# A change to a kernel

A Trainium2 kernel in raw Bass. Each change is traced through the code before it is run; then its result is given, and at the end why.

## The inputs

From the reference program:

~~~python
D_MODEL = 1024
BATCH = 1
SEQ = 512
DEPTH = 1
CHUNK = 64
Q_BLOCK = 128
N_HEADS = 8
HEAD_DIM = 64
ATTN_WIDTH = N_HEADS * 2 * HEAD_DIM
POOL_WINDOWS = (2, 4, 8, 16)
POOL_GROUP = 128
N_POOL_GROUPS = len(POOL_WINDOWS)
POOL_WIDTH = N_POOL_GROUPS * POOL_GROUP
IN_WIDTH = 3 * ATTN_WIDTH + POOL_WIDTH
N_BRANCHES = 2
N_BUCKETS = 32
MAX_DISTANCE = 128
MEM_LEN = 256
X_HEADS = 4
X_HEAD_DIM = D_MODEL // X_HEADS
N_EXPERTS = 32
TOP_K = 4
D_FF = D_MODEL
SWIGLU_ALPHA = 1.702
SWIGLU_LIMIT = 7.0
MOE_BLOCK = 128
EPS = 1e-6
kernel_name = "hybrid_diffattn_pool_moe_chunk_causal"
_drawn_inputs = setup_inputs
def setup_inputs(seed: int = 0) -> dict:
    key = jax.random.key(seed)
    ks = iter(jax.random.split(key, 40))
    L = DEPTH
    f32 = jnp.float32
    def nrm(shape, scale):
        return jax.random.normal(next(ks), shape, f32) * scale
    def gain(shape):
        return 1.0 + nrm(shape, 0.05)
    return {
        "x": nrm((BATCH, SEQ, D_MODEL), 1.0),
        "mem": nrm((BATCH, MEM_LEN, D_MODEL), 1.0),
        "norm_mix_g": gain((L, D_MODEL)),
        "w_in": nrm((L, D_MODEL, IN_WIDTH), D_MODEL ** -0.5),
        "lambda_q1": nrm((L, HEAD_DIM), 0.1),
        "lambda_k1": nrm((L, HEAD_DIM), 0.1),
        "lambda_q2": nrm((L, HEAD_DIM), 0.1),
        "lambda_k2": nrm((L, HEAD_DIM), 0.1),
        "rel_bias": nrm((N_BUCKETS, N_HEADS), 0.5),
        "subln_g": gain((L, 2 * HEAD_DIM)),
        "w_attn_up": nrm((L, ATTN_WIDTH, D_MODEL), ATTN_WIDTH ** -0.5),
        "pool_mix": nrm((L, N_POOL_GROUPS, POOL_GROUP, POOL_GROUP), POOL_GROUP ** -0.5),
        "pool_scale": 1.0 + nrm((L, POOL_WIDTH), 0.1),
        "w_pool_up": nrm((L, POOL_WIDTH, D_MODEL), POOL_WIDTH ** -0.5),
        "w_gate": nrm((L, D_MODEL, N_BRANCHES * D_MODEL), D_MODEL ** -0.5),
        "b_gate": nrm((L, N_BRANCHES * D_MODEL), 0.1),
        "w_out": nrm((L, D_MODEL, D_MODEL), D_MODEL ** -0.5),
        "norm_x_g": gain((L, D_MODEL)),
        "norm_mem_g": gain((L, D_MODEL)),
        "w_xq": nrm((L, D_MODEL, D_MODEL), D_MODEL ** -0.5),
        "w_xkv": nrm((L, D_MODEL, 2 * D_MODEL), D_MODEL ** -0.5),
        "w_xo": nrm((L, D_MODEL, D_MODEL), D_MODEL ** -0.5),
        "norm_ffn_g": gain((L, D_MODEL)),
        "w_router": nrm((L, D_MODEL, N_EXPERTS), D_MODEL ** -0.5),
        "b_router": nrm((L, N_EXPERTS), 0.01),
        "w_gu": nrm((L, N_EXPERTS, D_MODEL, 2 * D_FF), D_MODEL ** -0.5),
        "b_gu": nrm((L, N_EXPERTS, 2 * D_FF), 0.01),
        "w_down": nrm((L, N_EXPERTS, D_FF, D_MODEL), D_FF ** -0.5),
        "b_down": nrm((L, N_EXPERTS, D_MODEL), 0.01),
        "final_norm_g": gain((D_MODEL,)),
    }
def setup_inputs(seed=0):
    import zlib
    import numpy as np
    out = dict(_drawn_inputs(seed))
    spreads = {}
    factors = {'norm_x_g': 4.396, 'b_gu': 8.0, 'b_down': 8.0}
    for name, (base, spread) in spreads.items():
        noise = np.random.default_rng([zlib.crc32(name.encode()), seed]).standard_normal(out[name].shape)
        drawn = base * np.exp(spread * noise) if base else spread * noise
        out[name] = __import__('jax').numpy.asarray(drawn.astype(out[name].dtype))
    for name, factor in factors.items():
        out[name] = (out[name] * factor).astype(out[name].dtype)
    return out
~~~

## The kernel

This version passes the check below. Parts that the changes do not touch are left out, as marked.

~~~python
import math
from contextlib import ExitStack
import concourse.bass as bass
from concourse import mybir
from concourse.alu_op_type import AluOpType as ALU
F32 = mybir.dt.float32
F32R = mybir.dt.float32r
BF16 = mybir.dt.bfloat16
I32 = mybir.dt.int32
U32 = mybir.dt.uint32
ACT = mybir.ActivationFunctionType
AX = mybir.AxisListType
P = 128
D = 1024
KT = D // P
T = 512
TT = T // P
# ... lines 18 to 20 left out
PAD = 16
# ... lines 22 to 24 left out
E = 32
TOPK = 4
CAP = 96
EXTRA = T * TOPK // CAP
BLOCKS = E + EXTRA + 1
# ... lines 30 to 35 left out
RING = 4
# ... lines 37 to 64 left out
CHUNKS, DENSE_UNITS = plan_chunks()
# ... lines 66 to 84 left out
    at = 0
# ... lines 86 to 90 left out
def build(nc, A, out):
    with ExitStack() as ctx:
        def at(name, kb, shape, dt=F32):
            return nc.alloc_sbuf_tensor_at(name, shape, dt, offset=SB0 + int(kb * KB))
# ... lines 95 to 103 left out
        def sem(name):
            return ctx.enter_context(nc.semaphore(name))
# ... lines 106 to 129 left out
        X = at("X", 160, [P, TT, D])
# ... lines 131 to 145 left out
        zeros = at("zeros", 200, [P, D])
        junk_mem = at("junk_mem", 200, [P, D])
        junk_x = at("junk_x", 200, [P, D])
        qxT = at("qxT", 176, [P, KT, T])
        pT = at("pT", 192, [P, 2, 2, T])
# ... lines 151 to 161 left out
        sig = at("sig", 112, [CAP, D])
        lin = at("lin", 116, [CAP, D])
        hid = at("hid", 120, [CAP, D])
# ... lines 165 to 171 stand in the diff
        ones = small("ones", [P, P], BF16)
        lower = small("lower", [P, P], BF16)
        vecT = small("vecT", [P, 53])
# ... lines 175 to 189 left out
            late[0] += (size + 31) // 32 * 32
            return nc.alloc_sbuf_tensor_at(name, shape, dt, offset=SB0 + here)
        sel_gu = at("sel_gu", 182, [3 * E, CAP], BF16)
# ... lines 193 to 203 stand in the diff
        top8 = later("top8", [P, TT, 8])
        topi = later("topi", [P, TT, 8], U32)
        topif = later("topif", [P, TT, TOPK])
        hot = later("hot", [P, TT, TOPK, E])
# ... lines 208 to 212 left out
        base = later("base", [P, E])
        chosenb = later("chosenb", [P, TT, E], BF16)
        nth = later("nth", [P, TT, E])
        logitT = at("logitT", 202, [E, T])
        assert late[0] <= 204 * KB
        late[0] = 192 * KB
        picked = later("picked", [P, TT, TOPK, E])
        destf = later("destf", [P, TT * TOPK])
# ... lines 221 to 227 stand in the diff
        iota_s = at("iota_s", 150, [P, CAP])
        first_sel = at("first_sel", 140, [P, 2, TT, CAP])
        brt = at("brt", 149, [P, E])
        esum = at("esum", 149.25, [P, 2, TT])
        biasrep = at("biasrep", 152, [P, HEADS, RELW])
        vecs = at("vecs", 144, [53, P])
        lamrow = at("lamrow", 145, [P, 4, HD])
        lamjunk = at("lamjunk", 146.5, [P, 2, HD])
        relrow = at("relrow", 147, [P, E, HEADS])
# ... lines 237 to 245 stand in the diff
        act_emptied, dve_emptied = sem("act_emptied"), sem("dve_emptied")
        x_in = [sem(f"x_in{t}") for t in range(TT)]
        vecs_in, lam_in, rel_in, first_in, poolw_in, mem_in, x_again, wr_in = (
            sem(n) for n in ("vecs_in", "lam_in", "rel_in", "first_in", "poolw_in", "mem_in", "x_again", "wr_in"))
        gains_in, braw_in = sem("gains_in"), sem("braw_in")
        const_step, const_ready = sem("const_step"), sem("const_ready")
        chain = sem("chain")
        vec_ps, vec_ready = sem("vec_ps"), sem("vec_ready")
        sq_done, norm_ready, turned, turn_hi, turn_lo = (
            sem(n) for n in ("sq_done", "norm_ready", "turned", "turn_hi", "turn_lo"))
        lam_dots, lam_exp = sem("lam_dots"), sem("lam_exp")
        biasrep_ready, biasrep_out = sem("biasrep_ready"), sem("biasrep_out")
        bias_in, bias_masked = sem("bias_in"), sem("bias_masked")
        pool_ready, pool_ps, mix_ready, mix_hi, mix_lo = (
            sem(n) for n in ("pool_ready", "pool_ps", "mix_ready", "mix_hi", "mix_lo"))
        logits_ps, z_ready, neg_ready, exp_ready, w_ready, wT_ps, wT_ready, av_ps, av_read, asq_ready = (
            sem(n) for n in ("logits_ps", "z_ready", "neg_ready", "exp_ready", "w_ready", "wT_ps", "wT_ready",
                             "av_ps", "av_read", "asq_ready"))
        a_normed, aT_ps, aT_hi, aT_lo = (sem(n) for n in ("a_normed", "aT_ps", "aT_hi", "aT_lo"))
        merged_f, merged_h, merged_l = sem("merged_f"), sem("merged_h"), sem("merged_l")
        xl_ps, xneg, xexp, xp_ready, xpT_ps, xpT_ready, xo_ps, xo_hi, xo_lo = (
            sem(n) for n in ("xl_ps", "xneg", "xexp", "xp_ready", "xpT_ps", "xpT_ready", "xo_ps", "xo_hi", "xo_lo"))
        bias3_ready, hf_ready, hf_stored, hfT_ps, hfT_ready = (
            sem(n) for n in ("bias3_ready", "hf_ready", "hf_stored", "hfT_ps", "hfT_ready"))
        rl_ps, top_sub, top_exp, chosen_ready, rank_ps, count_ps, dest_ready, ctl_ready = (
            sem(n) for n in ("rl_ps", "top_sub", "top_exp", "chosen_ready", "rank_ps", "count_ps", "dest_ready",
                             "ctl_ready"))
        table_zeroed, table_filled, table_in = sem("table_zeroed"), sem("table_filled"), sem("table_in")
        late_const = sem("late_const")
        out_first, xo_first = sem("out_first"), sem("xo_first")
        rlT_ps, rlT_ready = sem("rlT_ps"), sem("rlT_ready")
        first_sel_ready, first_ps, first_ready = sem("first_sel_ready"), sem("first_ps"), sem("first_ready")
        zeros_ready = sem("zeros_ready")
        idx_copied, gathered, x_turned, x_hi, x_ready = (
            sem(n) for n in ("idx_copied", "gathered", "x_turned", "x_hi", "x_ready"))
        sel_gu_ready, sel_dn_ready, gu_biased, dn_biased = (
            sem(n) for n in ("sel_gu_ready", "sel_dn_ready", "gu_biased", "dn_biased"))
# ... lines 283 to 289 stand in the diff
        NORM_X, NORM_MEM, NORM_HX, NORM_FFN, NORM_OUT = range(5)
        SQ_BEFORE = {NORM_X: 0, NORM_MEM: TT, NORM_HX: TT + 2, NORM_FFN: 2 * TT + 2}
        W = {"q": (A["w_in"][0], 0), "k": (A["w_in"][0], D), "v": (A["w_in"][0], 2 * D), "u": (A["w_in"][0], 3 * D),
# ... lines 293 to 296 left out
        MAIN, TAIL = DENSE_UNITS - 4, DENSE_UNITS
# ... lines 298 to 304 left out
        def _(sp):
            for t in range(TT):
                sp.dma_start(x_raw[:, t, :], A["x"][0, t * P:(t + 1) * P, :]).then_inc(x_in[t], 16)
            sp.wait_ge(vecs_in, 16 * len(VEC_ROWS))
            def dense_unit(u):
                ch, half = UNITS[u]
                w, col = W[ch.name]
                if u >= RING:
                    sp.wait_ge(lo_done, u - RING + 1)
                src = w[half * 512:half * 512 + 512, col + ch.c * 512:col + ch.c * 512 + 512]
                dst = raw[:, u % RING, :].rearrange("p (k n) -> p k n", k=4)
                sp.dma_start(dst, src.rearrange("(k p) n -> p k n", p=P)).then_inc(raw_landed[u % RING], 16)
            for u in range(DENSE_UNITS):
                dense_unit(u)
            def gate_up_unit(e, k, m, lo_value=None):
                src = A["w_gu"][0][bass.ds(e, 1), k * P:(k + 1) * P, :].rearrange("a p n -> p (a n)")
                if lo_value is not None:
                    sp.wait_ge(lo_done, lo_value)
                sp.dma_start(raws[m % RAWS], src).then_inc(raw_landed[m % RAWS], 16)
            def down_unit(e, j, m, lo_value):
                src = A["w_down"][0][bass.ds(e, 1), 2 * j * P:(2 * j + 2) * P, :].rearrange(
                    "a (k p) n -> p (a k) n", p=P)
                sp.wait_ge(lo_done, lo_value)
# ... lines 328 to 331 left out
            sp.wait_ge(bias3_ready, 1)
# ... lines 333 to 336 left out
            with sp.Fori(1, E) as i:
                for k in range(KT):
                    gate_up_unit(i, k, k + 8, 12 * i + MAIN + k - RAWS + 1)
                for j in range(4):
                    down_unit(i - 1, j, j + 16, 12 * i + MAIN + 8 + j - RAWS + 1)
            for j in range(4):
                down_unit(E - 1, j, j + 8, 12 * E + MAIN + j - RAWS + 1)
            sp.wait_ge(ctl_ready, 1)
            n_over = sp.value_load(ctl[0:1, EXTRA:EXTRA + 1], min_val=0, max_val=EXTRA)
            with sp.If(n_over > 0):
                with sp.Fori(0, n_over) as n:
                    e = sp.value_load(ctl[0:1, bass.ds(n, 1)], min_val=0, max_val=E - 1)
                    for k in range(KT):
# ... lines 350 to 355 stand in the diff
            sp.wait_ge(out_stored, 16 * TT)
        @block.gpsimd
        def _(pool):
            g = nc.gpsimd
            g.memset(ones[:, :], 1.0).then_inc(const_step, 1)
            g.memset(ident[:, :], 0.0).then_inc(const_step, 1)
            pool.wait_ge(const_step, 2)
            g.affine_select(out=ident[:, :], in_=ident[:, :], compare_op=ALU.not_equal, fill=1.0, base=0,
                            pattern=[[-1, P]], channel_multiplier=1).then_inc(const_ready, 1)
            g.affine_select(out=lower[:, :], in_=ones[:, :], compare_op=ALU.is_gt, fill=0.0, base=0,
                            pattern=[[1, P]], channel_multiplier=-1).then_inc(const_ready, 1)
            pool.dma_start(relrow[:, :, :].rearrange("p b h -> p (b h)"), A["rel_bias"].rearrange(
                "(a b) h -> a (b h)", a=1).broadcast_to([P, E * HEADS])).then_inc(rel_in, 16)
            for n, name in enumerate(("lambda_q1", "lambda_k1", "lambda_q2", "lambda_k2")):
                pool.dma_start(lamrow[:, n, :], A[name][0:1, :].broadcast_to([P, HD])).then_inc(lam_in, 16)
            pool.dma_start(first16[:, :, :].rearrange("p g t -> p (g t)"), A["first_means"].broadcast_to([P, 4 * PAD])
# ... lines 372 to 382 left out
            for h in range(HEADS):
                if h >= 2:
                    pool.wait_ge(z_ready, 2 * TT * (h - 1))
                src = bass.AP(tensor=bias_rows.tensor, offset=h * P * RELW + P - 1, ap=[[RELW - 1, P], [1, T]])
                pool.dma_start(relbias[:, h % 2, :], src).then_inc(bias_in, 16)
                pool.wait_ge(bias_in, 16 * (h + 1))
                g.memset(relbias[0:CHUNK, h % 2, T - CHUNK:T], NEG).then_inc(bias_masked, 1)
            pool.wait_ge(av_ps, STEPS)
            g.memset(zeros[:, :], 0.0).then_inc(zeros_ready, 1)
# ... lines 392 to 396 left out
            pool.dma_start(X[:, :, :], A["x"][0].rearrange("(t p) d -> p t d", p=P)).then_inc(x_again, 16)
# ... lines 398 to 401 left out
            pool.wait_ge(xo_ps, 2 * XH)
            pool.dma_start(gain_ffn[:, :], A["norm_ffn_g"][0:1, :].broadcast_to([P, D])).then_inc(gains_in, 16)
            pool.dma_start(gain_out[:, :], A["final_norm_g"].rearrange("(a d) -> a d", a=1).broadcast_to([P, D])
# ... lines 405 to 418 stand in the diff
                   allow_small_or_imprecise_dtypes=True).then_inc(late_const, 1)
            g.memset(pick[:, :], 1.0).then_inc(const_step, 1)
            for n in range(3):
                pool.wait_ge(const_step, 4 + n)
# ... lines 423 to 433 stand in the diff
                                     in_offset=bass.IndirectOffsetOnAxis(ap=idx_cur[:, :], axis=0)
                                     ).then_inc(gathered, 16)
            def select(sel, e, ready, biased=None, used=None):
                pool.wait_ge(const_step, 7)
# ... lines 438 to 443 stand in the diff
                                     in_offset=bass.IndirectOffsetOnAxis(ap=first_idx[:, e:e + 1], axis=0)
                                     ).then_inc(gathered, 16)
            select(sel_gu, 0, sel_gu_ready)
            select(sel_dn, 0, sel_dn_ready)
            pool.wait_ge(hf_stored, 16 * TT)
            gather_first(0)
            pool.wait_ge(x_turned, 1)
# ... lines 451 to 470 stand in the diff
                with pool.Fori(E, n_over + E) as n:
                    e = pool.value_load(ctl[0:1, bass.ds(n - E, 1)], min_val=0, max_val=E - 1)
# ... lines 473 to 485 stand in the diff
            prepared = [0]
            def prep(u):
                act.wait_ge(raw_landed[u % RING], landed(u))
                if u >= RING:
                    act.wait_ge(unit_used, u - RING + 1)
                s.activation(whi[:, u % RING, :], raw[:, u % RING, :], ACT.Copy).then_inc(hi_done, 1)
# ... lines 492 to 500 left out
            def turn_evac(turn, base, hi, gcol):
                for k in range(KT):
                    act.wait_ge(turned, KT * turn + k + 1)
                    s.activation(hi[:, k, :], ps[:, (base + k) % 8, :], ACT.Copy, scale=vecT[:, gcol + k:gcol + k + 1]
                                 ).then_inc(turn_hi, 1)
            def read_chunk(ch, tile, last=4, extra=None, held_back=0):
# ... lines 507 to 509 left out
                for i in range(last):
                    ins = tile(i, ps[:, ch.bank + i, :])
                ins.then_inc(act_emptied, 1)
# ... lines 513 to 537 left out
            for it in range(STEPS + 4):
# ... lines 539 to 546 left out
                if 0 <= st < STEPS:
# ... lines 548 to 551 left out
                    s.activation(wtsT[:, st % 2, 0:kb, :], ps[:, 4 + st % 2, 0:kb * P].rearrange(
                        "p (k q) -> p k q", k=kb), ACT.Copy).then_inc(wT_ready, 1)
# ... lines 554 to 559 left out
                    s.activation(asq[:, :], qa[:, h, qt * P:(qt + 1) * P], ACT.Square,
                                 accum_out=ssa[:, TT * h + qt:TT * h + qt + 1]).then_inc(asq_ready, 1)
            for h in range(HEADS):
# ... lines 563 to 570 stand in the diff
            bg = vec_column("b_gate")
            for ch in OF["g0"]:
                read_chunk(ch, lambda i, b: s.activation(
                    branch[:, 4 * ch.c + i, :], b, ACT.Sigmoid, bias=vecT[:, bg + 4 * ch.c + i:bg + 4 * ch.c + i + 1]))
            for ch in OF["ya"]:
# ... lines 576 to 582 stand in the diff
                    gate1[:, 4 * ch.c + i, :], b, ACT.Sigmoid,
                    bias=vecT[:, bg + 8 + 4 * ch.c + i:bg + 8 + 4 * ch.c + i + 1]))
            gate1_evac(OF["g1"][0])
            mg = vec_column("norm_mem_g")
            for k in range(KT):
                act.wait_ge(turned, KT + k // 2 * 2 + 2)
                s.activation(mThi[:, k, :], ps[:, OF["mt"][0].bank + k // 2, k % 2 * MEM:(k % 2 + 1) * MEM], ACT.Copy,
                             scale=vecT[:, mg + k:mg + k + 1]).then_inc(turn_hi, 1)
# ... lines 591 to 594 left out
            for k in range(KT):
                act.wait_ge(merged_f, k + 1)
                s.activation(mergedhi[:, k, :], branch[:, k, :], ACT.Copy).then_inc(merged_h, 1)
            for ch in OF["xk"]:
                read_chunk(ch, lambda i, b: s.activation(kxT[:, 4 * ch.c + i, :], b[:, 0:MEM], ACT.Copy),
# ... lines 600 to 612 left out
            def cross_out(h):
                for j in range(2):
                    act.wait_ge(xo_ps, 2 * h + j + 1)
                    s.activation(oThi[:, 2 * h + j, :], ps[:, 4 + j, :], ACT.Copy).then_inc(xo_hi, 1)
            for it in range(XH * TT + 1):
# ... lines 618 to 622 left out
                if 0 <= st < XH * TT:
# ... lines 624 to 627 left out
                    s.activation(pT[:, h % 2, :, qt * P:(qt + 1) * P], ps[:, 2 + st % 2, 0:MEM].rearrange(
                        "p (k q) -> p k q", k=2), ACT.Copy).then_inc(xpT_ready, 1)
# ... lines 630 to 639 left out
            for t in range(TT):
                act.wait_ge(hf_ready, t + 1)
                act.dma_start(hf_rows[t * P:(t + 1) * P, :], hf_tile[t]).then_inc(hf_stored, 16)
            for k in range(KT):
                act.wait_ge(hfT_ps, k + 1)
                s.activation(hfT[:, k, :], ps[:, (OF["xo"][0].bank + k) % 8, :], ACT.Copy).then_inc(hfT_ready, 1)
            act.wait_ge(rlT_ps, 1)
            s.activation(logitT[:, :], ps[0:E, OF["xo"][0].bank, :], ACT.Copy).then_inc(rlT_ready, 1)
            prep_to(DENSE_UNITS + RING)
            act.wait_ge(top_sub, 1)
            s.activation(gatew[:, :], gatew[:, :], ACT.Exp).then_inc(top_exp, 1)
            def hi(m, raw_value, used_value):
                act.wait_ge(raw_landed[m % RAWS], raw_value)
                act.wait_ge(unit_used, used_value)
                s.activation(whi[:, m % RING, :], raws[m % RAWS], ACT.Copy).then_inc(hi_done, 1)
            def gate(i1):
                act.wait_ge(glu_ready, i1)
                s.activation(sig[:, :], glu[:, :], ACT.Sigmoid, scale=ALPHA).then_inc(sig_ready, 1)
            def x_part(i1):
                act.wait_ge(x_turned, i1)
                s.activation(xhi[:, :, :], ps[:, 6:8, :].rearrange("p b (k n) -> p (b k) n", n=P)[:, :, 0:CAP], ACT.Copy
                             ).then_inc(x_hi, 1)
            def a_part(i1):
# ... lines 663 to 675 stand in the diff
                if j == 11:
                    gate(1)
                    x_part(2)
                hi(j, moe_landed(j), U + j - RING + 1)
            def block(i, last=False):
                for j in range(4, 12):
                    if j == 7:
                        a_part(i + 0)
                    hi(j + 8, 32 * i + (moe_landed(j + 8) - 32), 12 * i + (MAIN + j - RING + 1))
                gate(i + 1)
                x_part(i + 2)
                for j in range(12, 16):
# ... lines 688 to 699 stand in the diff
                with act.Fori(0, n_over) as n:
                    for j in range(8):
                        hi(j, 32 * n + moe_landed(12 * E + j), 12 * n + (TAIL + 12 * E + j - RING + 1))
                    gate(n + (E + 1))
                    x_part(n + (E + 2))
# ... lines 705 to 713 stand in the diff
                    act.wait_ge(sq_done, 3 * TT + 2 + t)
                s.activation(junk_out[:, :], X[:, t, :], ACT.Square, accum_out=stat[:, NORM_OUT, t:t + 1]
                             ).then_inc(sq_done, 1)
        @block.vector
        def _(dve):
# ... lines 719 to 721 left out
            def link(ins):
                links[0] += 1
                ins.then_inc(chain, 1)
                dve.wait_ge(chain, links[0])
# ... lines 726 to 742 left out
            def norm(which, tiles, dst, src):
                dve.wait_ge(sq_done, SQ_BEFORE[which] + tiles[-1] + 1)
                rstd(stat[:, which, tiles[0]:tiles[-1] + 1], D)
                for t in tiles:
                    v_.tensor_scalar(dst(t), src(t), stat[:, which, t:t + 1], None, ALU.mult).then_inc(norm_ready, 1)
# ... lines 748 to 756 left out
            v_.tensor_scalar(gsub, vecT[:, sub:sub + 1], 1.0 - LAM_INIT, None, ALU.mult).then_inc(vec_ready, 1)
# ... lines 758 to 763 left out
            for n in range(2):
                ins = v_.tensor_tensor_reduce(lamjunk[:, n, :], lamrow[:, 2 * n, :], lamrow[:, 2 * n + 1, :], 1.0, 0.0,
                                              ALU.mult, ALU.add, lam4[:, n:n + 1])
            ins.then_inc(lam_dots, 1)
# ... lines 768 to 770 left out
            for i in range(3):
                ins = v_.memset(padded[i][:, 0:PAD], 0.0)
# ... lines 773 to 777 left out
            for g, w in enumerate(WINDOWS):
                cur, spare = 0, [1, 2]
                ins = v_.tensor_copy(padded[0][:, PAD:], ps[:, ch.bank + g, :])
                if g == len(WINDOWS) - 1:
                    ins.then_inc(dve_emptied, 1)
# ... lines 783 to 801 left out
            for g in range(4):
                dve.wait_ge(pool_ps, g + 1)
                v_.tensor_scalar(mixT[:, g, :], ps[:, OF["pm"][0].bank + g, :], vecT[:, pcol + g:pcol + g + 1], None,
                                 ALU.mult).then_inc(mix_ready, 1)
            dve.wait_ge(mix_ready, 4)
            v_.memset(newton[:, 0, 0:1], 0.0).then_inc(dve_emptied, 1)
            for it in range(STEPS + 3):
                if it < STEPS:
# ... lines 810 to 813 left out
                    for m in range(2):
                        v_.tensor_tensor_reduce(zexp[:, b, m, 0:n], ps[:, 2 * b + m, 0:n], relbias[:, h % 2, T - n:T],
                                                1.0, -3e38, ALU.add, ALU.max, att[:, b, m:m + 1]).then_inc(z_ready, 1)
                    dve.wait_ge(z_ready, 2 * it + 2)
                    v_.tensor_scalar(att[:, b, 2:4], att[:, b, 0:2], -1.0, None, ALU.mult).then_inc(neg_ready, 1)
                st = it - 1
                if 0 <= st < STEPS:
# ... lines 821 to 827 left out
                    v_.scalar_tensor_tensor(out=wts[:, b, 0:n], in0=zexp[:, b, 0, 0:n], scalar=att[:, b, 6:7],
                                            in1=zexp[:, b, 1, 0:n], op0=ALU.mult, op1=ALU.add).then_inc(w_ready, 1)
# ... lines 830 to 837 left out
            for h in range(HEADS):
                o = qa[:, h, :].rearrange("p (q d) -> p q d", q=TT)
                v_.tensor_tensor(o, o, ssa[:, h * TT:(h + 1) * TT].unsqueeze(2).broadcast_to([P, TT, P]),
                                 ALU.mult).then_inc(a_normed, 1)
# ... lines 842 to 851 left out
            for ch in OF["ya"]:
                dve.wait_ge(act_emptied, OF["g0"][ch.c].emptied)
                dve.wait_ge(unit_used, ch.end_unit)
                for i in range(4):
                    c = branch[:, 4 * ch.c + i, :]
                    ins = v_.tensor_tensor(c, ps[:, ch.bank + i, :], c, ALU.mult)
                ins.then_inc(dve_emptied, 1)
# ... lines 859 to 863 left out
            for k in range(KT):
                dve.wait_ge(turn_hi, KT + k // 2 * 2 + 2)
                ins = v_.scalar_tensor_tensor(
                    out=mTlo[:, k, :], in0=ps[:, OF["mt"][0].bank + k // 2, k % 2 * MEM:(k % 2 + 1) * MEM],
                    scalar=vecT[:, mg + k:mg + k + 1], in1=mThi[:, k, :].bitcast(F32), op0=ALU.mult, op1=ALU.subtract)
            ins.then_inc(dve_emptied, 1)
            prep_to(OF["g1"][-1].end_unit + RING)
            for ch in OF["yb"]:
                dve.wait_ge(act_emptied, OF["g1"][ch.c].emptied)
                dve.wait_ge(unit_used, ch.end_unit)
                for i in range(4):
                    c = gate1[:, 4 * ch.c + i, :]
                    ins = v_.tensor_tensor(c, ps[:, ch.bank + i, :], c, ALU.mult)
                ins.then_inc(dve_emptied, 1)
                dve.wait_ge(dve_emptied, ch.emptied)
                prep_to(ch.end_unit + RING)
                for i in range(4):
                    k = 4 * ch.c + i
                    v_.tensor_tensor(branch[:, k, :], branch[:, k, :], gate1[:, k, :], ALU.add).then_inc(merged_f, 1)
# ... lines 883 to 888 left out
            def residual(half, ch, first_done, count):
# ... lines 890 to 893 left out
                for i in range(2):
                    x = X[:, 2 * half + i, :]
                    ins = v_.tensor_tensor(x, ps[:, ch.bank + 2 * i:ch.bank + 2 * i + 2, :].rearrange(
                        "p b n -> p (b n)"), x, ALU.add)
                ins.then_inc(dve_emptied, 1)
# ... lines 899 to 910 left out
            for it in range(XH * TT + 1):
# ... lines 912 to 916 left out
                if 0 <= st < XH * TT:
                    dve.wait_ge(xexp, st + 1)
                    link(v_.reciprocal(xst[:, st % 4, 2:3], xst[:, st % 4, 1:2]))
                    v_.tensor_scalar(ex[:, st % 4, :], ex[:, st % 4, :], xst[:, st % 4, 2:3], None,
                                     ALU.mult).then_inc(xp_ready, 1)
# ... lines 922 to 934 left out
            for half in range(2):
# ... lines 936 to 938 left out
                for t in (2 * half, 2 * half + 1):
                    v_.scalar_tensor_tensor(out=hf_tile[t], in0=X[:, t, :], scalar=stat[:, NORM_FFN, t:t + 1],
                                            in1=gain_ffn[:, :], op0=ALU.mult, op1=ALU.mult).then_inc(hf_ready, 1)
# ... lines 942 to 948 left out
            def x_part(i1):
                dve.wait_ge(x_hi, i1)
                v_.tensor_tensor(xlo[:, :, :], ps[:, 6:8, :].rearrange("p b (k n) -> p (b k) n", n=P)[:, :, 0:CAP],
                                 xhi[:, :, :].bitcast(F32), ALU.subtract).then_inc(x_ready, 1)
            def a_part(i1):
                dve.wait_ge(a_hi, i1)
                v_.tensor_tensor(alo[:, :, :], ps[:, 6:8, :].rearrange("p b (k n) -> p (b k) n", n=P)[:, :, 0:CAP],
                                 ahi[:, :, :].bitcast(F32), ALU.subtract).then_inc(a_ready, 1)
            def gate(i1, used_value):
                dve.wait_ge(unit_used, used_value)
# ... lines 959 to 962 left out
                dve.wait_ge(glu_ready, i1)
                dve.wait_ge(gu_read, i1)
                v_.scalar_tensor_tensor(out=lin[:, :], in0=lin[:, :], scalar=1.0, in1=glu[:, :], op0=ALU.add,
                                        op1=ALU.mult).then_inc(t_ready, 1)
                dve.wait_ge(t_ready, i1)
                dve.wait_ge(sig_ready, i1)
                v_.tensor_tensor(hid[:, :], lin[:, :], sig[:, :], ALU.mult).then_inc(hid_ready, 1)
            dve.wait_ge(rl_ps, 1)
            link(v_.tensor_tensor(logit[:, :, :], ps[:, OF["xo"][0].bank + 1, 0:TT * E].rearrange("p (t e) -> p t e", t=TT),
                                  brt[:, :].unsqueeze(1).broadcast_to([P, TT, E]), ALU.add))
            for t in range(TT):
                ins = v_.max(top8[:, t, :], logit[:, t, :])
            link(ins)
            for t in range(TT):
                ins = v_.max_index(topi[:, t, :], top8[:, t, :], logit[:, t, :])
            link(ins)
            gw = gatew[:, :].rearrange("p (t k) -> p t k", t=TT)
# ... lines 980 to 986 stand in the diff
                                      [P, TT * TOPK, E]), ALU.is_equal))
            link(v_.tensor_reduce(chosen[:, :, :], hot[:, :, :, :].rearrange("p t k e -> p t e k"), AX.X, ALU.add
                                  ))
# ... lines 990 to 993 left out
            for e in range(2):
                for t in range(TT):
                    v_.tensor_scalar(first_sel[:, e, t, :], iota_s[:, :], rank[:, t, e:e + 1], chosen[:, t, e:e + 1],
                                     ALU.is_equal, ALU.mult).then_inc(first_sel_ready, 1)
# ... lines 998 to 1004 left out
            own = base
# ... lines 1006 to 1021 left out
            for j in range(3, (T - 1) // CAP + 1):
                link(v_.scalar_tensor_tensor(out=nth[:, :, :], in0=rank[:, :, :], scalar=float(j * CAP),
                                             in1=nth[:, :, :], op0=ALU.is_ge, op1=ALU.add))
            link(v_.tensor_tensor(nth[:, :, :], nth[:, :, :], over[:, :, :], ALU.add))
            link(v_.tensor_tensor(over[:, :, :], over[:, :, :], base[:, :].unsqueeze(1).broadcast_to([P, TT, E]),
                                  ALU.mult))
            link(v_.tensor_tensor(over[:, :, :], over[:, :, :], iota_e[:, :].unsqueeze(1).broadcast_to([P, TT, E]),
                                  ALU.add))
            link(v_.scalar_tensor_tensor(out=over[:, :, :], in0=nth[:, :, :], scalar=float(1 - CAP * BLOCKS),
                                         in1=over[:, :, :], op0=ALU.mult, op1=ALU.add))
            link(v_.scalar_tensor_tensor(out=rank[:, :, :], in0=rank[:, :, :], scalar=float(BLOCKS),
                                         in1=over[:, :, :], op0=ALU.mult, op1=ALU.add))
            for t in range(TT):
                ins = v_.tensor_tensor(picked[:, t, :, :], hot[:, t, :, :],
                                       rank[:, t, :].unsqueeze(1).broadcast_to([P, TOPK, E]), ALU.mult)
            link(ins)
            link(v_.tensor_reduce(destf[:, :], picked[:, :, :, :].rearrange("p t k e -> p (t k) e"), AX.X, ALU.add))
            v_.tensor_copy(dest[:, :], destf[:, :]).then_inc(dest_ready, 1)
# ... lines 1040 to 1046 stand in the diff
            link(v_.tensor_scalar(ctlf[:, 0:EXTRA], ctlf[:, 0:EXTRA], float(E - 1), None, ALU.min))
            link(v_.tensor_copy(ctlf[:, EXTRA:EXTRA + 1], upto[:, 16 + E - 1:16 + E]))
            v_.tensor_copy(ctl[0:1, :], ctlf[0:1, :]).then_inc(ctl_ready, 1)
# ... lines 1050 to 1055 left out
            def block(i, last=False):
                for j in range(4, 12):
                    if j == 7:
                        a_part(i + 0)
                    lo(j + 8, 12 * i + (MAIN + j + 1))
                gate(i + 1, 12 * i + (MAIN + 8))
                x_part(i + 2)
                for j in range(12, 16):
                    if last and j == 13:
                        a_part(i + 1)
                    lo(j + 8, 12 * i + (MAIN + j + 1))
            with dve.Fori(1, E - 1) as i:
# ... lines 1068 to 1070 left out
            with dve.If(n_over > 0):
                with dve.Fori(0, n_over) as n:
                    for j in range(8):
                        lo(j, 12 * n + (TAIL + 12 * E + j + 1))
                    gate(n + (E + 1), 12 * n + (TAIL + 12 * E + 8))
                    x_part(n + (E + 2))
                    for j in range(8, 12):
# ... lines 1078 to 1091 stand in the diff
                for tt in (t, t + 1):
                    v_.scalar_tensor_tensor(out=fin[:, tt, :], in0=X[:, tt, :],
                                            scalar=stat[:, NORM_OUT, tt:tt + 1], in1=gain_out[:, :],
                                            op0=ALU.mult, op1=ALU.mult).then_inc(fin_ready, 1)
        @block.tensor
        def _(pe):
            t_ = nc.tensor
            def split_product(dst, first, second, start, stop):
                t_.matmul(dst, first[0], second[0], start=start, stop=False)
                t_.matmul(dst, first[0], second[1], start=False, stop=False)
                return t_.matmul(dst, first[1], second[0], start=False, stop=stop)
# ... lines 1103 to 1106 left out
            def dense(ch, act_hi, act_lo, feature_major, ready=None, n=T, tiles=4):
                free_banks(ch)
                kts = 4 * ch.units
                for half in range(ch.units):
                    u = ch.first_unit + half
                    if ready:
                        pe.wait_ge(ready[0], ready[1][half])
                    pe.wait_ge(lo_done, u + 1)
                    for kk in range(4):
                        k = 4 * half + kk
                        for i in range(tiles):
                            if feature_major:
# ... lines 1119 to 1121 left out
                                dst = ps[:, ch.bank + i, 0:n]
                            else:
# ... lines 1124 to 1126 left out
                                dst = ps[:, ch.bank + i, :]
# ... lines 1128 to 1149 left out
            def turn(base, src, ready, before, done, second=None):
                for pair in range(2):
                    for k0 in (0, KT // 2):
                        if pair == 0 and k0 and second is not None:
                            pe.wait_ge(*second)
                        for t in (2 * pair, 2 * pair + 1):
                            pe.wait_ge(ready, before + t + 1)
# ... lines 1157 to 1163 left out
            t_.transpose(ps[:, 6, 0:53], vecs[:, :], ident[0:53, 0:53]).then_inc(vec_ps, 1)
# ... lines 1165 to 1312 left out
            def turn_x(i1, free=None):
                pe.wait_ge(gathered, 16 * i1)
# ... lines 1315 to 1320 left out
            def turn_a(i1, free):
                pe.wait_ge(hid_ready, i1)
# ... lines 1323 to 1327 left out
            def gate_up(i1, first_lo, free=None, halfway=None):
                pe.wait_ge(sel_gu_ready, i1)
# ... lines 1330 to 1333 left out
                mm.then_inc(gu_biased, 1)
                pe.wait_ge(x_ready, i1)
# ... lines 1336 to 1345 left out
            def down(i1, first_lo, free=None):
                pe.wait_ge(sel_dn_ready, i1)
                if free is not None:
                    pe.wait_ge(y_copied, free)
# ... lines 1350 to 1352 left out
                mm.then_inc(dn_biased, 1)
                pe.wait_ge(a_ready, i1)
# ... lines 1355 to 1402 left out
~~~

## The check

Each version is built for the chip and then run in the instruction-level simulator with its race detector on. The run must end, and the outputs must be finite and agree with the reference within bounds. A version can fail by a data race, a semaphore race, a deadlock, NaN or inf, wrong values, a read of memory that it has not written, or a refusal by the build. The simulator fills memory that was never written with NaN and refuses most reads of bytes that still belong to an earlier tile.

## Change 1, to the kernel above

~~~diff
--- before.py
+++ after.py
@@ -165,7 +165,8 @@
         ahi = at("ahi", 124, [P, KT, CAP], F32R)
         alo = at("alo", 136, [P, KT, CAP], F32R)
         ybuf = at("ybuf", 140, [CAP, D])
-        parts = at("parts", 0, [P, TT * TOPK, D])
+        added = at("added", 0, [P, TT, D])
+        mark = at("mark", 183.0625, [1, 2])
         junk_out = at("junk_out", 96, [P, D])
         fin = at("fin", 112, [P, TT, D])
         ident = small("ident", [P, P])
@@ -193,11 +194,12 @@
         sel_dn = at("sel_dn", 182.25, [3 * E, CAP], BF16)
         pick = at("pick", 182.5, [96, E], BF16)
         idx_cur = at("idx_cur", 182.75, [CAP, 1], I32)
-        slots = at("slots", 183, [CAP, BLOCKS], I32)
+        ycur = at("ycur", 183, [CAP, 2], I32)
+        slots = at("slots", 192, [CAP, BLOCKS, 2], I32)
         dest = at("dest", 183.25, [P, TT * TOPK], I32)
         gatew = at("gatew", 183.375, [P, TT * TOPK])
         ctl = at("ctl", 183.5, [1, EXTRA + 1], I32)
-        tok = at("tok", 183.625, [P, TT], I32)
+        entry = at("entry", 183.875, [P, TT * TOPK, 2], I32)
         tokf = at("tokf", 183.6875, [P, TT])
         first_idx = at("first_idx", 183.75, [CAP, 2], I32)
         logit = later("logit", [P, TT, E])
@@ -221,7 +223,7 @@
         assert late[0] <= 196 * KB
         tail_le = at("tail_le", 144, [P, EXTRA, E])
         ctlf = at("ctlf", 146.75, [P, EXTRA + 1])
-        zero_rows = at("zero_rows", 147.75, [BLOCKS, CAP], I32)
+        empty = at("empty", 150.5, [CAP, BLOCKS, 2], I32)
         iota_e = at("iota_e", 148.25, [P, E])
         over_base = at("over_base", 148.5, [P, E])
         iota_j = at("iota_j", 148.75, [P, EXTRA])
@@ -237,9 +239,9 @@
         first16 = at("first16", 198.5, [P, 4, PAD])
         poolw = at("poolw", 200, [P, 4, P])
         ps = ctx.enter_context(nc.psum_tensor("ps", [P, 8, 512], F32))
-        hf_rows = nc.dram_tensor("hf_rows", [T, D], F32, kind="Internal").ap()
-        slot_table = nc.dram_tensor("slot_table", [CAP * BLOCKS, 1], I32, kind="Internal").ap()
-        y_rows = nc.dram_tensor("y_rows", [CAP * BLOCKS, D], F32, kind="Internal").ap()
+        hf_rows = nc.dram_tensor("hf_rows", [T + CAP, D], F32, kind="Internal").ap()
+        slot_table = nc.dram_tensor("slot_table", [CAP * BLOCKS, 2], I32, kind="Internal").ap()
+        moe_rows = nc.dram_tensor("moe_rows", [T + CAP, D], F32, kind="Internal").ap()
         bias_rows = nc.dram_tensor("bias_rows", [HEADS, P, RELW], F32, kind="Internal").ap()
         raw_landed = [sem(f"raw_landed{i}") for i in range(RAWS)]
         hi_done, lo_done, unit_used = sem("hi_done"), sem("lo_done"), sem("unit_used")
@@ -283,7 +285,8 @@
         glu_ready, gu_read, sig_ready, t_ready, hid_ready, a_turned, a_hi, a_ready = (
             sem(n) for n in ("glu_ready", "gu_read", "sig_ready", "t_ready", "hid_ready", "a_turned",
                              "a_hi", "a_ready"))
-        y_copied, y_stored, moe_done = sem("y_copied"), sem("y_stored"), sem("moe_done")
+        rows_zeroed, ycur_ready, gate_ready = sem("rows_zeroed"), sem("ycur_ready"), sem("gate_ready")
+        y_copied, y_added, moe_done = sem("y_copied"), sem("y_added"), sem("moe_done")
         part_in = [sem(f"part_in{t}") for t in range(TT)]
         fin_sq, fin_ready, out_stored = sem("fin_sq"), sem("fin_ready"), sem("out_stored")
         block = ctx.enter_context(nc.Block())
@@ -350,6 +353,9 @@
                         gate_up_unit(e, k, k, 12 * n + (TAIL + 12 * E + k - RAWS + 1))
                     for j in range(4):
                         down_unit(e, j, j + 8, 12 * n + (TAIL + 12 * E + 8 + j - RAWS + 1))
+            sp.wait_ge(moe_done, 1)
+            for t in range(TT):
+                sp.dma_start(added[:, t, :], moe_rows[t * P:(t + 1) * P, :]).then_inc(part_in[t], 16)
             for t in range(TT):
                 sp.wait_ge(fin_ready, t + 1)
                 sp.dma_start(out[0, t * P:(t + 1) * P, :], fin[:, t, :]).then_inc(out_stored, 16)
@@ -405,14 +411,17 @@
                            ).then_inc(gains_in, 16)
             pool.wait_ge(bias3_ready, 1)
             pool.dma_start(brt[:, :], A["b_router"][0:1, :].broadcast_to([P, E])).then_inc(gains_in, 16)
-            g.memset(zero_rows[:, :], 0).then_inc(const_step, 1)
+            g.memset(mark[:, :], 0.0)
+            g.memset(empty[:, :, 1], 0).then_inc(const_step, 1)
+            g.iota(empty[:, :, 0], [[0, BLOCKS]], base=T, channel_multiplier=1).then_inc(late_const, 1)
             g.iota(iota_e[:, :], [[1, E]], base=0, channel_multiplier=0,
                    allow_small_or_imprecise_dtypes=True).then_inc(late_const, 1)
             g.iota(over_base[:, :], [[-1, E]], base=E - 1, channel_multiplier=0,
                    allow_small_or_imprecise_dtypes=True).then_inc(late_const, 1)
             g.iota(iota_j[:, :], [[1, EXTRA]], base=0, channel_multiplier=0,
                    allow_small_or_imprecise_dtypes=True).then_inc(late_const, 1)
-            g.iota(tok[:, :], [[P, TT]], base=0, channel_multiplier=1).then_inc(late_const, 1)
+            g.iota(entry[:, :, 0].rearrange("p (t k) -> p t k", t=TT), [[P, TT], [0, TOPK]], base=0, channel_multiplier=1
+                   ).then_inc(late_const, 1)
             g.iota(tokf[:, :], [[P, TT]], base=0, channel_multiplier=1,
                    allow_small_or_imprecise_dtypes=True).then_inc(late_const, 1)
             g.iota(iota_s[:, :], [[1, CAP]], base=0, channel_multiplier=0,
@@ -423,11 +432,14 @@
                 g.affine_select(out=pick[E * n:E * n + E, :], in_=pick[E * n:E * n + E, :], compare_op=ALU.is_equal,
                                 fill=0.0, base=0, pattern=[[-1, E]], channel_multiplier=1).then_inc(const_step, 1)
             pool.wait_ge(const_step, 7)
-            pool.dma_start(slot_table.rearrange("(b s) a -> b (s a)", s=CAP), zero_rows[:, :]).then_inc(table_zeroed, 16)
+            pool.wait_ge(late_const, 7)
+            pool.dma_start(slot_table.rearrange("(s b) a -> s (b a)", b=BLOCKS), empty[:, :, :].rearrange("s b a -> s (b a)")
+                           ).then_inc(table_zeroed, 16)
             def gather(block_column, copied, turned_before):
                 pool.wait_ge(table_in, 16)
                 pool.wait_ge(x_turned, turned_before)
-                g.tensor_copy(idx_cur[:, :], slots[:, bass.ds(block_column, 1)]).then_inc(idx_copied, 1)
+                g.tensor_copy(idx_cur[:, :], slots[:, bass.ds(block_column, 1), 0]).then_inc(idx_copied, 1)
+                pool.wait_ge(rows_zeroed, 16 * (TT + 2))
                 pool.wait_ge(hf_stored, 16 * TT)
                 pool.wait_ge(idx_copied, copied)
                 g.indirect_dma_start(out=xg[:, :], out_offset=None, in_=hf_rows,
@@ -438,6 +450,17 @@
                 if used is not None:
                     pool.wait_ge(biased, used)
                 g.tensor_copy(sel[:, :], pick[:, bass.ds(e, 1)].broadcast_to([3 * E, CAP])).then_inc(ready, 1)
+            def add_rows(block_column, ready, before=None):
+                if before is not None:
+                    pool.wait_ge(y_added, before)
+                g.tensor_copy(ycur[:, :], slots[:, bass.ds(block_column, 1), :].rearrange("s b a -> s (b a)")
+                              ).then_inc(ycur_ready, 1)
+                pool.wait_ge(rows_zeroed, 16 * (TT + 2))
+                pool.wait_ge(y_copied, ready)
+                pool.wait_ge(ycur_ready, ready)
+                g.tensor_tensor(mark[:, 0:1], ident[0:1, 0:1], ident[0:1, 1:2], ALU.add)
+                g.indirect_dma_start(out=moe_rows, out_offset=bass.IndirectOffsetOnAxis(ap=ycur[:, 0:1], axis=0),
+                                     in_=ybuf[:, :], in_offset=None, compute_op=ALU.add).then_inc(y_added, 16)
             def gather_first(e):
                 pool.wait_ge(first_ready, e + 1)
                 g.indirect_dma_start(out=xg[:, :], out_offset=None, in_=hf_rows,
@@ -451,20 +474,28 @@
             gather_first(1)
             select(sel_gu, 1, sel_gu_ready, gu_biased, 1)
             pool.wait_ge(table_zeroed, 16)
-            pool.wait_ge(late_const, 6)
             pool.wait_ge(dest_ready, 1)
+            pool.wait_ge(gate_ready, 1)
             for n in range(TT * TOPK):
                 g.indirect_dma_start(
                     out=slot_table, out_offset=bass.IndirectOffsetOnAxis(ap=dest[:, n:n + 1], axis=0),
-                    in_=tok[:, n // TOPK:n // TOPK + 1], in_offset=None).then_inc(table_filled, 16)
+                    in_=entry[:, n, :], in_offset=None).then_inc(table_filled, 16)
             pool.wait_ge(table_filled, 16 * TT * TOPK)
-            pool.dma_start(slots[:, :], slot_table.rearrange("(s b) a -> s (b a)", b=BLOCKS)).then_inc(table_in, 16)
+            pool.dma_start(slots[:, :, :].rearrange("s b a -> s (b a)"), slot_table.rearrange("(s b) a -> s (b a)", b=BLOCKS)
+                           ).then_inc(table_in, 16)
             gather(2, 1, 2)
             select(sel_dn, 1, sel_dn_ready, dn_biased, 1)
-            with pool.Fori(2, E) as i:
+            select(sel_gu, 2, sel_gu_ready, gu_biased, 2)
+            gather(3, 2, 3)
+            add_rows(0, 1)
+            select(sel_dn, 2, sel_dn_ready, dn_biased, 2)
+            with pool.Fori(3, E) as i:
                 select(sel_gu, i, sel_gu_ready, gu_biased, i + 0)
                 gather(i + 1, i, i + 1)
+                add_rows(i - 2, i - 1, 16 * i - 32)
                 select(sel_dn, i, sel_dn_ready, dn_biased, i + 0)
+            add_rows(E - 2, E - 1, 16 * (E - 2))
+            add_rows(E - 1, E, 16 * (E - 1))
             pool.wait_ge(ctl_ready, 1)
             n_over = pool.value_load(ctl[0:1, EXTRA:EXTRA + 1], min_val=0, max_val=EXTRA)
             with pool.If(n_over > 0):
@@ -473,13 +504,10 @@
                     select(sel_gu, e, sel_gu_ready, gu_biased, n + 0)
                     select(sel_dn, e, sel_dn_ready, dn_biased, n + 0)
                     gather(n + 1, n, n + 1)
-            pool.wait_ge(moe_done, 1)
-            for t in range(TT):
-                for k in range(TOPK):
-                    n = t * TOPK + k
-                    g.indirect_dma_start(out=parts[:, n, :], out_offset=None, in_=y_rows,
-                                         in_offset=bass.IndirectOffsetOnAxis(ap=dest[:, n:n + 1], axis=0)
-                                         ).then_inc(part_in[t], 16)
+                    add_rows(n, n + 1, 16 * n)
+                    pool.wait_ge(y_added, 16 * n + 16)
+            pool.wait_ge(y_added, 16 * E)
+            g.memset(mark[:, 1:2], 0.0).then_inc(moe_done, 1)
         @block.scalar
         def _(act):
             s = nc.scalar
@@ -563,8 +591,10 @@
                 act.wait_ge(aT_ps, h + 1)
                 s.activation(aThi[:, h, :], ps[:, (OF["g0"][0].bank + h) % 8, :], ACT.Copy, scale=gsub).then_inc(aT_hi, 1)
             act.wait_ge(zeros_ready, 1)
-            act.dma_start(y_rows.rearrange("(s b) d -> s b d", b=BLOCKS)[:, E:, :],
-                          zeros[0:CAP, :].unsqueeze(1).broadcast_to([CAP, BLOCKS - E, D])).then_inc(y_stored, 16)
+            for t in range(TT):
+                act.dma_start(moe_rows[t * P:(t + 1) * P, :], zeros[:, :]).then_inc(rows_zeroed, 16)
+            act.dma_start(moe_rows[T:, :], zeros[0:CAP, :]).then_inc(rows_zeroed, 16)
+            act.dma_start(hf_rows[T:, :], zeros[0:CAP, :]).then_inc(rows_zeroed, 16)
             for i in range(4):
                 s.activation(mixhi[:, i, :], mixT[:, i, :], ACT.Copy).then_inc(mix_hi, 1)
             prep_to(OF["v"][-1].end_unit + RING)
@@ -576,7 +606,7 @@
                 act.wait_ge(dve_emptied, ch.emptied)
                 prep_to(ch.end_unit + RING)
             act.wait_ge(mem_in, 16 * (MEM // P))
-            act.wait_ge(y_stored, 16)
+            act.wait_ge(rows_zeroed, 16 * (TT + 2))
             squares(NORM_MEM, range(MEM // P), lambda t: mem_raw[:, t, :], junk_mem[:, :])
             def gate1_evac(ch):
                 read_chunk(ch, lambda i, b: s.activation(
@@ -663,13 +693,11 @@
                 act.wait_ge(a_turned, i1)
                 s.activation(ahi[:, :, :], ps[:, 6:8, :].rearrange("p b (k n) -> p (b k) n", n=P)[:, :, 0:CAP], ACT.Copy
                              ).then_inc(a_hi, 1)
-            def store(i0, i1, used_value, stored_value):
-                act.wait_ge(y_stored, stored_value)
+            def weigh(i1, used_value):
+                act.wait_ge(ycur_ready, i1)
                 act.wait_ge(unit_used, used_value)
-                s.activation(ybuf[:, :], ps[0:CAP, 4:6, :].rearrange("p b n -> p (b n)"), ACT.Copy).then_inc(y_copied, 1)
-                dst = y_rows.rearrange("(s b) d -> s b d", b=BLOCKS)[:, bass.ds(i0, 1), :].rearrange("s a d -> s (a d)")
-                act.wait_ge(y_copied, i1)
-                act.dma_start(dst, ybuf[:, :]).then_inc(y_stored, 16)
+                s.activation(ybuf[:, :], ps[0:CAP, 4:6, :].rearrange("p b n -> p (b n)"), ACT.Copy, scale=ycur[:, 1:2].bitcast(F32)
+                             ).then_inc(y_copied, 1)
             U = DENSE_UNITS
             x_part(1)
             for j in range(4, 12):
@@ -688,12 +716,11 @@
                     if last and j == 13:
                         a_part(i + 1)
                     hi(j + 8, 32 * i + (moe_landed(j + 8) - 32), 12 * i + (MAIN + j - RING + 1))
-                store(i - 1, i + 0, 12 * i + (MAIN + 12), 16 * i)
+                weigh(i + 0, 12 * i + (MAIN + 12))
             with act.Fori(1, E - 1) as i:
                 block(i)
             block(E - 1, last=True)
-            store(E - 1, E, 12 * E + MAIN + 4, 16 * E)
-            act.wait_ge(y_stored, 16 * (E + 1))
+            weigh(E, 12 * E + MAIN + 4)
             act.wait_ge(ctl_ready, 1)
             n_over = act.value_load(ctl[0:1, EXTRA:EXTRA + 1], min_val=0, max_val=EXTRA)
             with act.If(n_over > 0):
@@ -705,9 +732,7 @@
                     for j in range(8, 12):
                         hi(j, 32 * n + moe_landed(12 * E + j), 12 * n + (TAIL + 12 * E + j - RING + 1))
                     a_part(n + (E + 1))
-                    store(n + E, n + (E + 1), 12 * n + (TAIL + 12 * E + 12), 16 * n + 16 * (E + 1))
-                    act.wait_ge(y_stored, 16 * n + 16 * (E + 2))
-            s.activation(junk_out[:, 0:1], ones[:, 0:1], ACT.Copy).then_inc(moe_done, 1)
+                    weigh(n + (E + 1), 12 * n + (TAIL + 12 * E + 12))
             for t in range(TT):
                 act.wait_ge(fin_sq, t + 1)
                 if t > 0:
@@ -980,7 +1005,7 @@
             v_.tensor_tensor(gw, top8[:, :, 0:TOPK], top8[:, :, 0:1].broadcast_to([P, TT, TOPK]),
                              ALU.subtract).then_inc(top_sub, 1)
             link(v_.tensor_copy(topif[:, :, :], topi[:, :, 0:TOPK]))
-            dve.wait_ge(late_const, 6)
+            dve.wait_ge(late_const, 7)
             link(v_.tensor_tensor(hot[:, :, :, :].rearrange("p t k e -> p (t k) e"),
                                   iota_e[:, :].unsqueeze(1).broadcast_to([P, TT * TOPK, E]),
                                   topif[:, :, :].rearrange("p t k -> p (t k)").unsqueeze(2).broadcast_to(
@@ -1040,7 +1065,8 @@
             dve.wait_ge(top_exp, 1)
             link(v_.tensor_reduce(esum[:, 0, :], gw, AX.X, ALU.add))
             link(v_.reciprocal(esum[:, 1, :], esum[:, 0, :]))
-            link(v_.tensor_tensor(gw, gw, esum[:, 1, :].unsqueeze(2).broadcast_to([P, TT, TOPK]), ALU.mult))
+            v_.tensor_tensor(entry[:, :, 1].bitcast(F32).rearrange("p (t k) -> p t k", t=TT), gw,
+                             esum[:, 1, :].unsqueeze(2).broadcast_to([P, TT, TOPK]), ALU.mult).then_inc(gate_ready, 1)
             link(v_.tensor_tensor(tail_le[:, :, :], upto[:, 16:].unsqueeze(1).broadcast_to([P, EXTRA, E]),
                                   iota_j[:, :].unsqueeze(2).broadcast_to([P, EXTRA, E]), ALU.is_le))
             link(v_.tensor_reduce(ctlf[:, 0:EXTRA], tail_le[:, :, :], AX.X, ALU.add))
@@ -1078,14 +1104,8 @@
                         lo(j, 12 * n + (TAIL + 12 * E + j + 1))
                     a_part(n + (E + 1))
             for t in range(TT):
-                dve.wait_ge(part_in[t], 16 * TOPK)
-                for k in range(TOPK):
-                    n = t * TOPK + k
-                    ins = v_.scalar_tensor_tensor(out=X[:, t, :], in0=parts[:, n, :], scalar=gatew[:, n:n + 1],
-                                                  in1=X[:, t, :], op0=ALU.mult, op1=ALU.add)
-                    if k < TOPK - 1:
-                        link(ins)
-                ins.then_inc(fin_sq, 1)
+                dve.wait_ge(part_in[t], 16)
+                v_.tensor_tensor(X[:, t, :], X[:, t, :], added[:, t, :], ALU.add).then_inc(fin_sq, 1)
             for t in range(0, TT, 2):
                 dve.wait_ge(sq_done, 3 * TT + 2 + t + 2)
                 rstd(stat[:, NORM_OUT, t:t + 2], D)
~~~

### Trace

**Step 1, the hunks in order.**
- `parts` (64 KiB at 0) becomes `added` (16 KiB at 0); `mark`, 8 bytes, appears at 183.0625.
- `slots` moves to 192 with two words per slot; `ycur` takes 183; `tok` becomes `entry` at 183.875.
- `zero_rows` becomes `empty` at 150.5.
- `hf_rows` grows by CAP rows, `slot_table` has two columns, `y_rows` becomes `moe_rows` [608, D].
- `y_stored` goes; `rows_zeroed`, `ycur_ready`, `gate_ready`, `y_added` come.
- SP loads `added` after `moe_done`.
- Pool builds `empty` and `entry`; `late_const` counts to 7; `add_rows` scatters with add; one trip is peeled from the loop.
- ACT zeroes DRAM rows; `store` becomes `weigh`.
- DVE writes gates into `entry[:, :, 1]` and adds `added` to X.

**Step 2, space.** EXTRA = 2048 // 96 = 21 and BLOCKS = 54. `slots` and `empty` are 54 * 2 * 4 = 432 bytes each. `empty` covers 150.5 to 150.92; `iota_s` ends at 150.375 and `biasrep` starts at 152. `ycur` ends at 187400 bytes and `mark` starts at 187456. `entry` takes 128 bytes and ends exactly at 184; `first_idx` at 183.75 ends 8 bytes on, and `tokf` 16 bytes after 183.6875. None of these overlap.

**Step 3, does `slots` at 192 overlap something alive?** `picked` starts at 192 and spans 2048 bytes. Its last reader is the linked `tensor_reduce` into `destf`, before `dest_ready`, which Pool waits for before the scatters and the `slots` load. `destf` starts at 194, clear of `slots`. The places of the two extra raw slots and of `gain_ffn` and `gain_out` are in lines left out, so no fault can be based on them.

**Step 4, constants.** `const_step`: ones, ident, `empty[:, :, 1]`, pick, three selects = 7. `late_const`: empty column 0, iota_e, over_base, iota_j, entry, tokf, iota_s = 7. The table DMA waits for both 7s. DVE waits 7 too, and it writes `entry[:, :, 1]` later, different words from the iota's.

**Step 5, table contents.** `empty[s, b]` = (T + s, 0), and table row s * 54 + b matches dest = rank * BLOCKS + block. The 16 scatters wait for `table_zeroed`, `dest_ready` and `gate_ready`. The gate needs `top_exp`, which ACT gives right after `top_sub`, before its MoE work, so no cycle arises. An entry is (token, gate bits). Used slots name distinct tokens within one expert, and empty ones name T + s. Indices in one DMA are therefore unique, as the Trainium skill's DMA page demands of accumulate scatters.

**Step 6, empty slots.** They gather `hf_rows[T+s]`, zeroed by ACT. Blocks 0 and 1 use `first_idx`, possibly another index in an empty slot; the weight there is 0 and the result finite, so 0 goes to a spare row. `gather_first` has no `rows_zeroed` wait: is that a race with the zero DMA? ACT passes `rows_zeroed >= 96` before NORM_MEM and only later issues the `hf_stored` DMAs that Pool waits for. That orders it. The count is 4 + 1 + 1 = 6 DMAs = 96.

**Step 7, are the gate bits safe in an I32 copy?** `g.tensor_copy(ycur, slots...)` is I32 to I32. If it went through fp32, a pattern near 2^30 would lose about 6 low bits, roughly 1e-5 relative or less on the gate; the index stays exact. Small index and zero are unharmed. ACT takes `ycur[:, 1:2].bitcast(F32)` as a [96, 1] scale, a legal pointer operand.

**Step 8, `add_rows` by trips.** (0,1): copy, `ycur_ready` 1, wait `y_copied` 1, add. i=3: block 1, ready 2, before 16*3-32 = 16. i=17: block 15, ready 16, before 240. i=31: block 29, ready 30, before 464 = 16*29. Then (30,31,480) and (31,32,496). Overflow n=32: block 32, ready 33, before 512, then a wait for 528. Each value is all prior adds finished, so two accumulates never overlap and partial completions cannot meet a wait early.

**Step 9, reuse of `ycur` and `ybuf`.** `ycur` is rewritten after the previous add ended, which itself followed `y_copied`, so ACT's scale read is over. `weigh(i1)` waits `ycur_ready >= i1`, which follows `y_added >= 16*(i1-1)`, so `ybuf` is free. `ycur_ready` also closes the Pool copy-to-DMA read. The first `ybuf` write at 140 follows the use of `first_sel`, through `first_ready` and the gathers.

**Step 10, deadlock?** In ACT `block(1)`, `x_part(3)` needs block 2 gathered; `gather(2,1,2)` precedes any add. `weigh(1)` needs `ycur_ready` 1, after `dn_biased` 1, `gu_biased` 2, `x_turned` 3 on Pool. None of these needs `y_copied` 1; the selects they need are already issued. Next, `select(sel_dn, 2)` needs `dn_biased` 2, thus `sel_dn_ready` 2, already given.

Trip 3: `gu_biased` 3 needs `sel_gu_ready` 3, already given; `x_turned` 4 needs the fourth gather, `gather(3)`, issued. `weigh(2)` gets `ycur_ready` 2 inside the same `add_rows`. At the end `x_part(33)` needs the gather of block 32, done in trip 31 before its add; `weigh(31)` follows select 31 and down(31). Overflow n=32 gathers block 33 before waiting for `y_copied` 33. The PE call order is left out, but ACT's own order keeps turn and down ahead of each `weigh`. No cycle appears.

**Step 11, gather counts.** `idx_copied`: 1, 2, then i, up to 31; overflow 32. These equal the preceding copies. Peeling covers experts 0, 1, 2 and the loop 3 to 31.

**Step 12, `mark`.** The `tensor_tensor` reads `ident`, written long before; Pool's wait on `av_ps` reaches it through PE. All writes of `mark` are on partition 0, hence one Q7 core, none is read, and Pool's waits on `late_const` and `ycur_ready` stand between those that share bytes. The operands are all SBUF and legal on Pool.

**Step 13, the tail.** `moe_done` follows `y_added` 512, or the last overflow add. That chain passes `y_copied` and `unit_used`, so ring reads under 0 to 16 KiB and users of 112 to 128 have ended before SP writes `added` and DVE writes `fin`. Each `part_in` gets 16, matching the new wait. ACT's removed `y_stored` waits guarded only its own stores. Accumulating from Pool is the SWDGE case the DMA page allows.

**Step 14, weighing.** No fault is met. The riskiest access is the accumulating scatter into `moe_rows` with its reuse of `ybuf`; `pool.wait_ge(y_added, before)`, ahead of the `ycur_ready` increment, closes it. What remains is the unseen tenant around 192 KiB and the builder's treatment of the new views. The forecast is a pass.

Verdict before the run: it passes the check (chance of passing: 79 in 100).

### Result

The version passed the check. It also gave the right result on a Trainium2 chip.

## Why change 1 passed

A near version read memory that it had not written, or went out of bounds:

~~~text
RuntimeError: Attempt to read data for sbuf tensor entry_139 (id: 96) accessed memory that's potentially conflicting with
  - entry_gate_140 (line 94, 
~~~

From that version to this one (the hunks that bear on the fault; 3 others are left out):

~~~diff
--- before.py
+++ after.py
@@ -196,5 +196,4 @@
         idx_cur = at("idx_cur", 182.75, [CAP, 1], I32)
         ycur = at("ycur", 183, [CAP, 2], I32)
-        ygate = at("ygate", 183, [CAP, 2])
         slots = at("slots", 192, [CAP, BLOCKS, 2], I32)
         dest = at("dest", 183.25, [P, TT * TOPK], I32)
@@ -202,5 +201,4 @@
         ctl = at("ctl", 183.5, [1, EXTRA + 1], I32)
         entry = at("entry", 183.875, [P, TT * TOPK, 2], I32)
-        entry_gate = at("entry_gate", 183.875, [P, TT * TOPK, 2])
         tokf = at("tokf", 183.6875, [P, TT])
         first_idx = at("first_idx", 183.75, [CAP, 2], I32)
@@ -699,5 +697,5 @@
                 act.wait_ge(ycur_ready, i1)
                 act.wait_ge(unit_used, used_value)
-                s.activation(ybuf[:, :], ps[0:CAP, 4:6, :].rearrange("p b n -> p (b n)"), ACT.Copy, scale=ygate[:, 1:2]
+                s.activation(ybuf[:, :], ps[0:CAP, 4:6, :].rearrange("p b n -> p (b n)"), ACT.Copy, scale=ycur[:, 1:2].bitcast(F32)
                              ).then_inc(y_copied, 1)
             U = DENSE_UNITS
@@ -1068,5 +1066,5 @@
             link(v_.tensor_reduce(esum[:, 0, :], gw, AX.X, ALU.add))
             link(v_.reciprocal(esum[:, 1, :], esum[:, 0, :]))
-            v_.tensor_tensor(entry_gate[:, :, 1].rearrange("p (t k) -> p t k", t=TT), gw,
+            v_.tensor_tensor(entry[:, :, 1].bitcast(F32).rearrange("p (t k) -> p t k", t=TT), gw,
                              esum[:, 1, :].unsqueeze(2).broadcast_to([P, TT, TOPK]), ALU.mult).then_inc(gate_ready, 1)
             link(v_.tensor_tensor(tail_le[:, :, :], upto[:, 16:].unsqueeze(1).broadcast_to([P, EXTRA, E]),
~~~

The place most easily broken is the table that holds two kinds of word. `entry` is one I32 tensor: Pool's iota writes `entry[:, :, 0]`, DVE writes gate bits through `entry[:, :, 1].bitcast(F32)`, and each scatter reads `entry[:, n, :]`. Every access carries the name `entry`. `dve.wait_ge(late_const, 7)` puts the DVE write after the iota, and `pool.wait_ge(gate_ready, 1)` puts the scatters after both. The scale is likewise read from the tensor that Pool wrote, as `ycur[:, 1:2].bitcast(F32)`, behind `act.wait_ge(ycur_ready, i1)`.

The near version declared `entry_gate` at 183.875 over the same bytes and wrote the gates under that name. Its message says that a read of `entry_139` met memory "potentially conflicting with" `entry_gate_140`: the bytes then belonged to another tensor. The rule comes from the message and the check's text: for most reads, bytes must be read under the tensor that last wrote them, and a bitcast keeps the tensor. `ygate` over `ycur` had the same form; the run stopped on `entry`, so that pair is not run.

The accumulating scatters also hold: `pool.wait_ge(y_added, before)` stands ahead of `ycur_ready`, so adds never overlap and `ybuf` is not rewritten early.

The trace in hindsight. The forecast was right. Steps 8 and 9 close the accumulate and buffer reuse. Step 5 notes that gate bits go into `entry`, but no step tests under which name they are written and read, the point on which the near version failed.

The numbers of step 2 stand: `ycur` ends at 183 * 1024 + 8 = 187400 bytes, and `mark` starts at 187456. Step 13 is false where it says that ACT's removed `y_stored` waits "guarded only its own stores". The wait before NORM_MEM also protected `zeros` from the writes to `junk_mem` on the same bytes, and `rows_zeroed` replaces it. The waits before the old `moe_done` also put the stores to `y_rows` ahead of Pool's gathers, and the `y_added` waits before the new `moe_done` now order the adds ahead of SP's loads.

Steps 3, 10 and 13 rest partly on left-out lines; step 7 guesses at an fp32 copy. The pass settles the tenant at 192 KiB and the bitcast views.

To carry over. When a change packs floats and integers into one hand-placed SBUF buffer, check that each write and read goes through the same tensor, with a bitcast view, and not through a second tensor placed on the same bytes.
